# A change to a kernel

A Trainium2 kernel in raw Bass. Each change is traced through the code before it is run; then its result is given, and at the end why.

## The inputs

From the reference program:

~~~python
D_MODEL = 1024
BATCH = 1
SEQ = 256
DEPTH = 2
PLE_DIM = 256
ROPE_THETA = 500000.0
NORM_EPS = 1e-6
Q_BLOCK = 128
DA_HEADS = 4
DA_DQK = 64
DA_DV = 2 * DA_DQK
DA_ROT = DA_DQK // 4
SSD_HEADS = 8
SSD_HEADDIM = 64
SSD_DINNER = SSD_HEADS * SSD_HEADDIM
SSD_GROUPS = 2
SSD_DSTATE = 128
SSD_CONV = 4
SSD_CHUNK = 128
SSD_CONV_DIM = SSD_DINNER + 2 * SSD_GROUPS * SSD_DSTATE
GLA_HEADS = 4
GLA_DK = 64
GLA_DV = 128
GLA_GATE_RANK = 16
GLA_GATE_NORMALIZER = 16.0
GLA_CHUNK = 64
DA_WIDTH = DA_HEADS * DA_DV
GLA_WIDTH = GLA_HEADS * GLA_DV
MIX_WIDTH = DA_WIDTH + SSD_DINNER + GLA_WIDTH
D_FF = -(-8 * D_MODEL // (3 * 256)) * 256
IN_SIZES = (
    DA_HEADS * 2 * DA_DQK,
    DA_HEADS * 2 * DA_DQK,
    DA_WIDTH,
    SSD_DINNER,
    SSD_CONV_DIM,
    SSD_HEADS,
    GLA_HEADS * GLA_DK,
    GLA_HEADS * GLA_DK,
    GLA_WIDTH,
    GLA_WIDTH,
    GLA_GATE_RANK,
)
IN_COLS = sum(IN_SIZES)
IN_SPLITS = tuple(int(v) for v in np.cumsum(IN_SIZES)[:-1])
DEPTH_2 = 4
def setup_inputs(seed=0):
    out = dict(first_inputs(seed))
    for name, value in second_inputs(seed + 1).items():
        if name != "x":
            out[name + "_2"] = value
    return out
def setup_inputs(seed=0):
    import zlib
    import numpy as np
    out = dict(_drawn_inputs(seed))
    spreads = {}
    factors = {'da_q_norm': 5.793,
     'da_k_norm': 5.641,
     'da_lambda_q1': 4.074,
     'da_lambda_k2': 3.647,
     'da_sub_norm': 5.756,
     'ssd_conv_b': 2.928,
     'ssd_norm': 4.26,
     'gla_b_gate': 8.0,
     'gla_norm': 7.303,
     'ffn_norm': 3.312,
     'norm_gain_2': 7.431,
     'moba_qk_gain_2': 8.0,
     'swa_qk_gain_2': 8.0,
     'swa_sinks_2': 200.0}
    for name, (base, spread) in spreads.items():
        noise = np.random.default_rng([zlib.crc32(name.encode()), seed]).standard_normal(out[name].shape)
        drawn = base * np.exp(spread * noise) if base else spread * noise
        out[name] = __import__('jax').numpy.asarray(drawn.astype(out[name].dtype))
    for name, factor in factors.items():
        out[name] = (out[name] * factor).astype(out[name].dtype)
    return out
~~~

## The kernel

This version passes the check below. Parts that the changes do not touch are left out, as marked.

~~~python
import math
from contextlib import ExitStack
import numpy as np
import concourse.bass as bass
from concourse import mybir
F32 = mybir.dt.float32
F32R = mybir.dt.float32r
BF16 = mybir.dt.bfloat16
I32 = mybir.dt.int32
ALU = mybir.AluOpType
ACT = mybir.ActivationFunctionType
AX = mybir.AxisListType.X
P = 128
D = 1024
KT = D // P
S = 256
TT = S // P
FF = 2816
NF = FF // P
DEPTH = 2
DEPTH_2 = 4
# ... lines 22 to 27 left out
ADA_TILES = 6 * KT
TWO_PI_PARTS = (6.28125, 0.0019340515136718750, 1.2556659146e-06)
def constants():
# ... lines 31 to 33 left out
    ones = np.ones((P, P))
# ... lines 35 to 60 left out
    at, cols = {}, 0
    for name, a in parts.items():
        at[name] = (cols, cols + a.shape[1])
# ... lines 64 to 73 left out
SSD = dict.fromkeys("""ssd_conv ssd_u ssd_ln ssd_da ssd_act ssd_cum ssd_cumc ssd_xtok ssd_cb ssd_xe ssd_st
                       ssd_m ssd_stc ssd_y ssd_yg ssd_sq ssd_ss ssd_rs ssd_yn""".split(), 1) | dict(ssd_dif=2, ssd_dec=2)
GLA = dict.fromkeys("""gla_lr gla_pgk gla_u gla_ls gla_scan gla_ked gla_e gla_ev gla_dec gla_kee gla_tr gla_kt gla_att
                       gla_attm gla_states gla_st gla_o gla_sq gla_ss gla_rs gla_yn""".split(), 1)
# ... lines 78 to 84 stand in the diff
    if what == "down":
        return 3 * f + (4 if f < NF - 1 else 2) if isinstance(f, int) else 3 * f + 4
    if isinstance(f, int) and f == 0:
        return 0 if what == "gate" else 1
    return 3 * f - (1 if what == "gate" else 0)
def schedule():
    phases, at = [], {}
    def phase(kind, counts, **more):
        phases.append((kind, dict(at), more))
        for k, v in counts.items():
            at[k] = at.get(k, 0) + v
    def slots(base, uses):
        return {f"slot{base + n}": u for n, u in enumerate(uses)}
# ... lines 98 to 104 stand in the diff
            counts.update(w_high=2, **slots(SLOT_FF, [1, 1]))
        phase("norm", counts, split=split, **more)
    def attention(kind, n, **more):
# ... lines 108 to 114 stand in the diff
        counts = dict(silu_ready=NF, mid=NF, mid_high=NF, mid_ready=NF, up_done=NF, down_done=NF,
# ... lines 116 to 122 stand in the diff
        attention("da", 4, layer=l)
        for g in range(2):
            phase("ssd", dict(SSD, **slots(SLOT_MIX, [1] * 8), **slots(SLOT_SMALL, [1])), layer=l, g=g)
        for g in range(2):
# ... lines 127 to 143 stand in the diff
def two_stacks(nc, a, table_dram, cols, out):
    phases = schedule()
    ctx = ExitStack()
    with ctx:
        ctx.enter_context(nc.allow_non_contiguous_dma(reason="small parameters"))
        def sb(name, shape, dt=F32):
            return ctx.enter_context(nc.sbuf_tensor(name, shape, dt))
        const = sb("const", [P, table_dram.shape[1]])
        xT = sb("xT", [P, KT, S])
        hT = sb("hT", [P, KT, S])
        sqT = sb("sqT", [P, KT, S])
        x_rows = sb("x_rows", [P, TT, D])
        p_rows = sb("p_rows", [P, TT, 256])
        wslot = sb("wslot", [P, SLOT_SMALL, D])
        wsmall = sb("wsmall", [P, 4, 256])
        pcol = sb("pcol", [P, 4, P])
        ada_bias = pcol[:, 2:4, :]
# ... lines 161 to 172 left out
        c_act = sb("c_act", [P, KT])
        mod = sb("mod", [P, DEPTH_2, ADA_TILES])
        mod_gain = sb("mod_gain", [P, DEPTH_2, 2, KT])
# ... lines 176 to 178 left out
        rs = sb("rs", [P, S])
        head_work = sb("head_work", [P, 5, 512])
        sq2, rs2, qkn, qkc, qk = (head_work[:, n, :] for n in range(5))
# ... lines 182 to 195 left out
        sink_now = sb("sink_now", [P, 2])
        y_sb = sb("y_sb", [P, 512])
# ... lines 198 to 203 stand in the diff
        cum = sb("cum", [P, 8])
        xe = sb("xe", [P, 4, 64])
# ... lines 206 to 215 left out
        h_hi = sb("h_hi", [P, KT, S], F32R)
        h_lo = sb("h_lo", [P, KT, S], F32R)
        w_hi = sb("w_hi", [P, PART_DOWN + 1, D], F32R)
# ... lines 219 to 225 stand in the diff
        bank = ctx.enter_context(nc.psum_tensor("bank", [P, 4, 512], F32))
        names = sorted({k for _, at, _ in phases for k in at if not k.startswith(("slot", "extra", "high", "unit_done"))})
        sem = {k: ctx.enter_context(nc.semaphore(k)) for k in names}
        slot_full = [ctx.enter_context(nc.semaphore(f"slot_full{n}")) for n in range(N_SLOTS)]
        slot_used = [ctx.enter_context(nc.semaphore(f"slot_used{n}")) for n in range(N_SLOTS)]
        slot_high = [ctx.enter_context(nc.semaphore(f"slot_high{n}")) for n in range(SLOT_FF)]
        unit_done = [ctx.enter_context(nc.semaphore(f"unit_done{n}")) for n in range(SLOT_FF)]
# ... lines 233 to 235 left out
        consts_ready = ctx.enter_context(nc.semaphore("consts_ready"))
# ... lines 237 to 246 left out
        def C(name, lo=0, hi=None):
            b, e = cols[name]
            return const[:, b + lo:(e if hi is None else b + hi)]
        def B(n, lo=0, hi=512):
            return bank[:, n, lo:hi]
# ... lines 252 to 274 left out
        loads = [
            (pos_i[:, :], a["positions"][0:1, :].broadcast_to([P, S])),
            (rows(0, 0, 16), a["attn_norm"].rearrange(tiles, p=P)),
            (rows(0, 16, 32), a["ffn_norm"].rearrange(tiles, p=P)),
            (rows(0, 32, 96), a["norm_gain_2"].rearrange("l n (t p) -> (l n t) p", p=P)),
            (rows(0, CONV_B, C_ROW), a["ssd_conv_b"].rearrange(tiles, p=P)),
# ... lines 281 to 302 left out
        block = ctx.enter_context(nc.Block())
        @block.sync
        def _(sp):
            def unit(w, row_tiles, col, width=P):
                return w[0:row_tiles * P, bass.ds(col, width)].rearrange("(k p) c -> p k c", p=P)
            def mix_slot(n):
                return wslot[:, n, :].rearrange("p (k c) -> p k c", k=KT)
            def load(n, dst, src, uses):
                sp.wait_ge(slot_used[n], uses)
                sp.dma_start(dst, src).then_inc(slot_full[n], 16)
# ... lines 313 to 316 left out
            for kind, at, ph in phases:
# ... lines 318 to 380 left out
                elif kind == "ffn":
                    wg, wu, wd = ffn_weights(ph)
                    ada = ph["ada"]
                    g_s, u_s, d_s = SLOT_FF, SLOT_FF + 1, SLOT_FF + 2
                    def ada_unit(n, col, need):
                        src = a["ada_w_2"][ada][2 * P * n:2 * P * n + 2 * P, bass.ds(col, ADA_BLOCK)]
                        load(SLOT_ADA + n, wslot[:, SLOT_ADA + n, :].rearrange("p (j c) -> p j c", j=2),
                             src.rearrange("(j p) c -> p j c", p=P), need)
# ... lines 389 to 398 left out
                    with sp.Fori(0, NF // 2 - 1) as i:
                        cols = [sp.snap((2 * i + b) * P + P) for b in range(2)]
                        rows = [sp.snap((2 * i + b) * P) for b in range(2)]
                        need = [sp.snap(2 * i + (base[n] + n % 2 + 1)) for n in range(6)]
# ... lines 403 to 411 left out
                    if ada is not None:
                        for n in range(ADA_SLOTS):
                            ada_unit(n, (ADA_BLOCKS - 1) * ADA_BLOCK, ADA_BLOCKS - 1 + u[SLOT_ADA + n] + 1)
                elif kind == "ple":
# ... lines 416 to 425 stand in the diff
            sp.dma_start(out[0].rearrange("(t p) d -> p t d", p=P), x_rows[:, :, :]).then_inc(stored, 16)
            sp.wait_ge(stored, 16)
        @block.tensor
        def _(pe):
            for n in range(N_SLOTS):
                pe.sem_inc(slot_used[n], 1)
            def wk(n, k):
                return wslot[:, n, P * k:P * k + P]
            def feature_tile(n, dst, uses, at=None):
                pe.wait_ge(slot_full[n], uses)
                for k in range(KT):
                    if at is not None:
                        pe.wait_ge(sem["h_ready"], at + k + 1)
                    mm = pe.matmul(dst, wk(n, k), hT[:, k, :], start=(k == 0), stop=(k == KT - 1))
                mm.then_inc(slot_used[n], 1)
                return mm
            def token_tiles(n, dst, uses):
                pe.wait_ge(slot_full[n], uses)
                for t in range(TT):
                    for k in range(KT):
                        mm = pe.matmul(dst(t), hT[:, k, P * t:P * t + P], wk(n, k), start=(k == 0), stop=(k == KT - 1))
                mm.then_inc(slot_used[n], 1)
            def three(dst, w, cols, hi, lo, start, stop):
# ... lines 449 to 454 stand in the diff
                pe.wait_ge(slot_used[n], ready)
                for k in range(KT):
                    if first is not None:
# ... lines 458 to 471 stand in the diff
                return mm
            def clear_acc():
# ... lines 474 to 476 left out
            def add_out(n, y, tiles=range(KT), free=True):
                for m in tiles:
                    mm = pe.matmul(acc[:, m, :], wk(n, m), y, start=False, stop=False, skip_group_check=True)
                if free:
                    mm.then_inc(slot_used[n], 1)
            pe.wait_ge(consts_ready, 1)
# ... lines 483 to 492 left out
            def attention(ph, at, first_h):
# ... lines 494 to 529 left out
                def values(i):
# ... lines 531 to 534 left out
                    pe.wait_ge(consts_ready, 1)
                    for hh in range(heads):
                        c = slice(width * hh, width * hh + width)
                        pe.matmul(bank[c, y_bank, 0:256], v_sb[:, 0, c], pt[:, hh, 0:256], start=True, stop=False)
                        mm = pe.matmul(bank[c, y_bank, 128:256], v_sb[:, 1, c], pt[:, hh, 256:384], start=False, stop=True)
# ... lines 540 to 549 stand in the diff
                def out_sums(i):
                    pe.wait_ge(sem["y_sq"], g("y_sq") + i + 1)
                    pe.matmul(B(2, 0, 256), C("ones"), ysq[:, 0:256], start=True, stop=True).then_inc(sem["y_ss"], 1)
                def out(i):
                    pe.wait_ge(slot_used[3], g("slot3") + i + 2)
                    pe.wait_ge(sem["y_ready"], g("y_ready") + i + 1)
                    split_out(PART_DOWN).then_inc(unit_done[3], 1)
# ... lines 557 to 596 left out
            for kind, at, ph in phases:
# ... lines 598 to 602 left out
                            pe.wait_ge(sem["squares"], g("squares") + k // 2 + 1)
                        mm = pe.matmul(B(0, 0, 256), C("ones"), sqT[:, k, :], start=(k == 0), stop=(k == KT - 1))
                    mm.then_inc(sem["sumsq"], 1)
# ... lines 606 to 662 left out
                elif kind == "gla":
# ... lines 664 to 692 left out
                    for c in range(3):
                        t, r = c // 2, slice(64 * (c % 2), 64 * (c % 2) + 64)
                        for hh in range(2):
                            d = slice(64 * hh, 64 * hh + 64)
                            dst = bank[d, 3, 0:P] if c == 1 else bank[d, 2, 256 + 64 * c:384 + 64 * c]
# ... lines 698 to 713 left out
                    pe.matmul(B(2), C("ones"), ysq[:, :], start=True, stop=True).then_inc(sem["gla_ss"], 1)
# ... lines 715 to 718 left out
                elif kind == "ffn":
                    ada = ph["ada"]
                    def up(f, b, first=False):
                        for n in range(2):
                            s = SLOT_FF + n
                            pe.wait_ge(slot_used[s], g(f"slot{s}") + f + 1)
                            for k in range(KT):
                                if first and n == 0:
                                    pe.wait_ge(sem["h_parts"], g("h_parts") - KT + k + 1)
# ... lines 728 to 730 left out
                    def down(f, b):
                        s = SLOT_FF + 2
                        pe.wait_ge(slot_used[s], g(f"slot{s}") + f + 2)
                        pe.wait_ge(sem["mid_ready"], g("mid_ready") + f + 1)
                        for m in range(KT):
# ... lines 736 to 752 stand in the diff
                    up(0, 0, first=True)
                    two_chunks(0, None)
                    with pe.Fori(1, NF // 2 - 1) as i:
# ... lines 756 to 767 stand in the diff
                    for kk in range(2):
                        for t in range(TT):
                            mm = pe.transpose(B(2, 256 * kk + P * t, 256 * kk + P * t + P), p_rows[:, t, P * kk:P * kk + P], ident)
                    mm.then_inc(sem["ple_t"], 1)
                    pe.wait_ge(sem["x_ready"], g("x_ready"))
                    pe.wait_ge(sem["ple_tc"], g("ple_tc") + 1)
# ... lines 774 to 780 stand in the diff
                                           stop=(k == KT - 1))
                        mm.then_inc(slot_used[s], 1)
                        s = SLOT_SMALL + 2 + b
                        pe.wait_ge(slot_full[s], 16 * (g(f"slot{s}") + i + 1))
                        for k in range(2):
                            mm = pe.matmul(B(2 * b + 1, 0, 256), wsmall[:, 2 + b, P * k:P * k + P],
                                           qk[:, 256 * k:256 * k + 256], start=(k == 0), stop=(k == 1))
                        mm.then_inc(slot_used[s], 1)
                    for b in range(2):
                        ple_tile(0, b, False)
                    with pe.Fori(1, KT // 2) as i:
                        for b in range(2):
                            ple_tile(i, b, True)
                elif kind == "store":
# ... lines 795 to 800 left out
        def _(act):
# ... lines 802 to 805 left out
            def copy(dst, src):
                return act.activation(dst, src, ACT.Copy)
# ... lines 808 to 828 left out
            act.activation(c_act[:, :], pcol[:, 0, C_ROW:SSD_G], ACT.Silu).then_inc(cact_ready, 1)
            act.wait_ge(x_turned, 1)
            load_p(0)
            def mix_high(n, part, loads):
# ... lines 833 to 839 stand in the diff
                mix_full = lambda n, i: unit_loads(at, att, n, i)
                heads = 1 if att == "da" else 2
                def whole(i, prior, more=True):
                    if i is not None:
                        act.wait_ge(unit_done[1], g("unit_done1") + i + 1)
                        if att == "sb":
                            copy(qk[:, :], B(0)).then_inc(sem["qk_ready"], 1)
                        else:
                            act.activation(sq2[:, :], B(0), ACT.Square).then_inc(sem["qk_sq"], 1)
                    if prior is not None:
                        for hh in range(heads):
# ... lines 851 to 853 left out
                            else:
                                act.wait_ge(sem["p_tr"], g("p_tr") + heads * prior + hh + 1)
                                copy(pt[:, hh, :], bank[:, 2 + hh, 0:384]).then_inc(sem["pt_ready"], 1)
# ... lines 857 to 859 left out
                    if prior is not None:
                        act.wait_ge(sem["pv_done"], g("pv_done") + prior + 1)
                        if att == "da":
                            act.activation(ysq[:, 0:256], B(1, 0, 256), ACT.Square).then_inc(sem["y_sq"], 1)
# ... lines 864 to 870 stand in the diff
                        inverse_root(rs[:, :], B(2, 0, 256), P).then_inc(sem["y_rs"], 1)
                    if i is not None and more:
                        for n in range(2):
                            mix_high(n, n, mix_full(n, i + 1))
                    if prior is not None and att == "da":
                        act.wait_ge(sem["y_whole"], g("y_whole") + prior + 1)
                        copy(y_hi[:, 0:256], y_sb[:, 0:256]).then_inc(sem["y_high"], 1)
                    if i is None:
                        return
                    for hh in range(2):
# ... lines 881 to 883 left out
                        else:
# ... lines 885 to 887 left out
                            if att == "swa":
                                act.activation(esink[:, 2 * hh:2 * hh + 2], nmx[:, 2 * hh:2 * hh + 2], ACT.Exp,
                                               bias=sink_now[:, hh:hh + 1])
# ... lines 891 to 898 stand in the diff
                whole(0, None)
# ... lines 900 to 903 left out
            def high(n, part, loads):
                act.wait_ge(slot_full[n], loads)
                copy(w_hi[:, part, :], wslot[:, n, :]).then_inc(sem["w_high"], 1)
            for kind, at, ph in phases:
                g = lambda k: at.get(k, 0)
# ... lines 909 to 915 stand in the diff
                            high(SLOT_FF + n, n, 16 * (g(f"slot{SLOT_FF + n}") + 1))
                    for q in range(4):
                        act.wait_ge(sem["x_ready"], g("x_ready") - 3 + q)
                        act.activation(sqT[:, 2 * q:2 * q + 2, :], xT[:, 2 * q:2 * q + 2, :], ACT.Square)\
                           .then_inc(sem["squares"], 1)
# ... lines 921 to 929 stand in the diff
                    act.wait_ge(sem["ssd_u"], g("ssd_u") + 1)
# ... lines 931 to 934 left out
                    act.activation(dts[:, 3, :], dts[:, 2, :], ACT.Ln, bias=1.0).then_inc(sem["ssd_ln"], 1)
                    act.wait_ge(sem["ssd_conv"], g("ssd_conv") + 1)
                    act.activation(xbc[:, :, :], conv[:, :, :], ACT.Silu)
                    act.wait_ge(slot_used[5], g("slot5") + 2)
# ... lines 939 to 991 left out
                elif kind == "ple":
                    act.wait_ge(sem["ple_t"], g("ple_t") + 1)
                    if ph["layer"] + 1 < DEPTH:
                        load_p(ph["layer"] + 1)
                    copy(qk[:, :], B(2)).then_inc(sem["ple_tc"], 1)
# ... lines 997 to 1003 stand in the diff
        @block.vector
        def _(dve):
            def stt(out, x, scalar, y, op0=ALU.mult, op1=ALU.mult):
                return dve.scalar_tensor_tensor(out=out, in0=x, scalar=scalar, in1=y, op0=op0, op1=op1)
            dve.memset(zero[:, :], 0.0)
            dve.memset(epst[:, :], EPS)
            dve.memset(attm[:, :, :], 0.0).then_inc(consts_ready, 1)
            dve.wait_ge(x_turned, 1)
            for q in range(4):
                dve.tensor_copy(xT[:, 2 * q:2 * q + 2, :], acc[:, 2 * q:2 * q + 2, :]).then_inc(sem["x_ready"], 1)
            dve.wait_ge(params_turned, 1)
            for n, r in enumerate((P, N_B, 96, 96)):
                last = dve.tensor_copy(pcol[:, n, 0:r], B(0, P * n, P * n + r))
# ... lines 1017 to 1056 left out
            def attention(ph, at):
# ... lines 1058 to 1100 left out
                def whole(i, prior, more=True):
# ... lines 1102 to 1115 left out
                    if att == "sb":
# ... lines 1117 to 1127 left out
                        for hh in range(2):
                            dve.wait_ge(sem["sb_log"], g("sb_log") + 2 * i + hh + 1)
                            dve.tensor_tensor(sm[:, hh, :], sm[:, hh, :], pr[:, hh, :], ALU.add)
# ... lines 1131 to 1138 stand in the diff
                    dve.tensor_tensor(two(qkc[:, :]), two(qkn[:, :]), per_tile(cos, 2), ALU.mult)
                    dve.wait_ge(sem["qk_rot"], g("qk_rot") + i + 1)
                    dve.tensor_tensor(two(qk[:, :]), two(B(0)), per_tile(sin, 2), ALU.mult)
                    dve.drain()
                    dve.tensor_tensor(qk[:, :], qk[:, :], qkc[:, :], ALU.add).then_inc(sem["qk_ready"], 1)
# ... lines 1144 to 1152 left out
                    for hh in range(2):
# ... lines 1154 to 1160 left out
                            dve.tensor_scalar(nmx[:, 2 * hh:2 * hh + 2], mx[:, 2 * hh:2 * hh + 2], sink_now[:, hh:hh + 1],
                                              -1.0, ALU.max, ALU.mult).then_inc(sem["negmax"], 1)
# ... lines 1163 to 1175 stand in the diff
            for kind, at, ph in phases:
                g = lambda k: at.get(k, 0)
                if kind == "norm":
# ... lines 1179 to 1207 stand in the diff
                    l, gr = ph["layer"], ph["g"]
                    tile_of = (2 * gr, 2 * gr + 1, 4 + gr, 6 + gr)
                    wcol = lambda w, j: pcol[:, 1, 32 * l + 8 * w + tile_of[j]:32 * l + 8 * w + tile_of[j] + 1]
                    for half in range(2):
                        dve.wait_ge(slot_used[1 + 2 * half], g(f"slot{1 + 2 * half}") + 2)
                        for w in range(3, -1, -1):
                            for j in (2 * half, 2 * half + 1):
                                src = B(half, 256 * (j % 2), 256 * (j % 2) + 256)
                                if w == 3:
                                    cb = CONV_B + 8 * l + tile_of[j]
                                    last = dve.tensor_scalar(conv[:, j, :], src, wcol(3, j), pcol[:, 0, cb:cb + 1], ALU.mult, ALU.add)
                                else:
                                    lag = 3 - w
                                    last = stt(conv[:, j, lag:S], src[:, 0:S - lag], wcol(w, j), conv[:, j, lag:S], ALU.mult, ALU.add)
# ... lines 1222 to 1288 left out
                elif kind == "gla":
# ... lines 1290 to 1313 left out
                    for r in (0, 64):
                        view = lambda ap: ap[r:r + 64].rearrange("p h (t s) -> p h t s", t=TT)[:, :, :, r:r + 64]
                        tri = C("tri64")[r:r + 64].unsqueeze(1).unsqueeze(1).broadcast_to([64, 2, TT, 64])
                        last = dve.tensor_tensor(view(attm[:, :, :]), view(bank[:, 0:2, 0:256]), tri, ALU.mult)
# ... lines 1318 to 1326 left out
                    two = lambda ap: ap.rearrange("p (a s) -> p a s", a=2)
# ... lines 1328 to 1330 left out
                elif kind == "add":
                    last, freed = ph["last"]
                    done = slot_used[int(last[4:])] if last[:4] == "slot" else \
                        unit_done[int(last[9:])] if last[:4] == "unit" else sem[last]
                    dve.wait_ge(done, g(last) + freed)
                    for q in range(4):
                        if ph["gate"] is None:
                            last = dve.tensor_tensor(xT[:, 2 * q:2 * q + 2, :], xT[:, 2 * q:2 * q + 2, :],
                                                     acc[:, 2 * q:2 * q + 2, :], ALU.add)
                        else:
                            l, part = ph["gate"]
                            for m in (2 * q, 2 * q + 1):
                                last = stt(xT[:, m, :], acc[:, m, :], mod[:, l, 8 * part + m:8 * part + m + 1], xT[:, m, :],
                                           ALU.mult, ALU.add)
# ... lines 1345 to 1370 stand in the diff
                            for n, what in enumerate(("gate", "up")):
                                low(SLOT_FF + n, 2 * (1 - b) + n, count + split_index(what, f + 1))
                        dve.wait_ge(sem["silu_ready"], g("silu_ready") + f + 1)
                        dve.tensor_tensor(mid[:, b, :], silu_g[:, b, :], B(b, 256, 512), ALU.mult).then_inc(sem["mid"], 1)
                        low(SLOT_FF + 2, PART_DOWN, count + split_index("down", f))
                        dve.wait_ge(sem["mid_high"], g("mid_high") + f + 1)
# ... lines 1377 to 1383 stand in the diff
                        for b in range(2):
# ... lines 1385 to 1398 stand in the diff
                            s = SLOT_SMALL + 2 + b
                            dve.wait_ge(slot_used[s], g(f"slot{s}") + i + 2)
                            dve.wait_ge(sem["ple_s"], 2 * i + (g("ple_s") + b + 1))
                            dve.tensor_tensor(sqT[:, bass.ds(2 * i + b, 1), :], silu_g[:, b:b + 1, :], bank[:, 2 * b + 1:2 * b + 2, 0:256],
                                              ALU.mult).then_inc(sem["ple_d"], 1)
                    dve.drain()
                    for q in range(4):
                        dve.tensor_tensor(xT[:, 2 * q:2 * q + 2, :], xT[:, 2 * q:2 * q + 2, :], sqT[:, 2 * q:2 * q + 2, :],
                                          ALU.add).then_inc(sem["x_ready"], 1)
                elif kind == "store":
                    dve.wait_ge(x_turned, 2)
                    for t in range(TT):
                        last = dve.tensor_copy(x_rows[:, t, :], acc[:, 4 * t:4 * t + 4, :].rearrange("p m s -> p (m s)"))
# ... lines 1412 to 1434 left out
~~~

## The check

Each version is built for the chip and then run in the instruction-level simulator with its race detector on. The run must end, and the outputs must be finite and agree with the reference within bounds. A version can fail by a data race, a semaphore race, a deadlock, NaN or inf, wrong values, a read of memory that it has not written, or a refusal by the build. The simulator fills memory that was never written with NaN and refuses most reads of bytes that still belong to an earlier tile.

## Change 1, to the kernel above

~~~diff
--- before.py
+++ after.py
@@ -78,7 +78,7 @@
 ADA_SLOTS = 4
 ADA_BLOCK = ADA_SLOTS * P
 ADA_BLOCKS = 6 * D // ADA_BLOCK
-SLOT_MIX, SLOT_ADA, SLOT_FF, SLOT_SMALL = 0, 4, 8, 11
+SLOT_MIX, SLOT_PLE, SLOT_ADA, SLOT_FF, SLOT_SMALL = 0, 2, 4, 8, 11
 N_SLOTS = 15
 PART_DOWN = 4
 def split_index(what, f):
@@ -98,7 +98,11 @@
     def split(uses):
         return {f"{k}{n}": u for n, u in enumerate(uses) for k in ("slot", "high", "unit_done")}
     def norm(split="", **more):
-        counts = dict(squares=4, sumsq=1, rstd=1, h_ready=KT)
+        counts = dict(squares=4, sumsq=1, rstd=1)
+        if split != "ffn" or more["stack"] == 1:
+            counts.update(h_ready=KT)
+        if more["gain"][0] == "two":
+            counts.update(h_scaled=KT)
         if split:
             counts.update(h_high=KT, h_parts=KT)
         if split == "ffn":
@@ -108,7 +112,9 @@
         counts = {k: v * n for k, v in KINDS[kind].items()}
         if kind == "swa":
             counts.update(extra1=n, extra2=n)
-        phase("att", dict(counts, **split([n] * 4)), att=kind, n=n, **more)
+        counts.update(split([n] * 4))
+        counts.update(high2=0, unit_done2=0)
+        phase("att", counts, att=kind, n=n, **more)
     def add(**more):
         phase("add", dict(x_ready=4), **more)
     def ffn(ada=None, **more):
@@ -116,7 +122,9 @@
                       w_high=3 * NF - 2, **slots(SLOT_FF, [NF - 1, NF - 1, NF]))
         if ada is not None:
             counts.update(ada_sums=ADA_BLOCKS, **slots(SLOT_ADA, [ADA_BLOCKS] * ADA_SLOTS))
+        start = dict(at)
         phase("ffn", counts, ada=ada, **more)
+        return start
     phase("setup", dict(x_ready=4))
     for l in range(DEPTH):
         norm(gain=("attn", l), split="att", att="da")
@@ -127,17 +135,27 @@
             phase("gla", dict(GLA, **slots(SLOT_MIX, [1] * 8), **slots(SLOT_SMALL + 1, [1])), layer=l, g=g)
         add(gate=None, last=("slot7", 1))
         norm(gain=("ffn", l), split="ffn", layer=l, stack=1)
-        ffn(ada=l, layer=l, stack=1)
+        ada_at = ffn(ada=l, layer=l, stack=1)
         add(gate=None, last=("down_done", 0))
+        phase("ada_units", {}, ada=l, start=ada_at)
         phase("ple", dict(ple_t=1, ple_tc=1, ple_s=KT, ple_d=KT, x_ready=4,
-                          **slots(SLOT_SMALL + 2, [4] * 2), **slots(SLOT_MIX + 4, [4] * 2)), layer=l)
+                          **slots(SLOT_SMALL + 2, [4] * 2), **slots(SLOT_PLE, [4] * 2)), layer=l)
+        phase("ada_end", {}, ada=l, start=ada_at)
+    ada_at = None
     for l in range(DEPTH_2):
         kind = ("sb", "moba", "swa")[l % 3]
         norm(gain=("two", l, 0), split="att", att=kind)
+        if ada_at:
+            phase("ada_units", {}, ada=l + 1, start=ada_at)
         attention(kind, 8, layer=l)
+        if ada_at:
+            phase("ada_end", {}, ada=l + 1, start=ada_at)
         add(gate=(l, 2), last=("unit_done3", 0))
         norm(gain=("two", l, 1), split="ffn", layer=l, stack=2)
-        ffn(ada=l + 2 if l + 2 < DEPTH_2 else None, layer=l, stack=2)
+        ada = l + 2 if l + 2 < DEPTH_2 else None
+        ada_at = ffn(ada=ada, layer=l, stack=2)
+        if ada is None:
+            ada_at = None
         add(gate=(l, 5), last=("down_done", 0))
     phase("store", dict())
     return phases
@@ -198,6 +216,7 @@
         y_hi = sb("y_hi", [P, 512], F32R)
         y_lo = sb("y_lo", [P, 512], F32R)
         ysq = sb("ysq", [P, 512])
+        ada_part, ada_rows = qkc, ysq
         conv, xbc = (x_rows[:, n, :].rearrange("p (j s) -> p j s", j=4) for n in range(2))
         z_sb = sb("z_sb", [P, 2, S])
         dts = sb("dts", [P, 8, 8])
@@ -219,7 +238,6 @@
         w_lo = sb("w_lo", [P, PART_DOWN + 1, D], F32R)
         attm = sb("attm", [P, 2, S])
         st_sb = pt[:, 0, :]
-        ada_part, ada_rows = qkc, qkn
         zero = sb("zero", [1, 512], BF16)
         epst = sb("epst", [P, 1])
         acc = ctx.enter_context(nc.psum_tensor("acc", [P, KT, S], F32))
@@ -416,10 +434,10 @@
                     l = ph["layer"]
                     with sp.Fori(0, KT // 2) as i:
                         col = [sp.snap((2 * i + b) * P) for b in range(2)]
-                        need = [sp.snap(i + u[SLOT_MIX + 4 + b] + 1) for b in range(2)]
+                        need = [sp.snap(i + u[SLOT_PLE + b] + 1) for b in range(2)]
                         sneed = [sp.snap(i + u[SLOT_SMALL + 2 + b] + 1) for b in range(2)]
                         for b in range(2):
-                            load(4 + b, mix_slot(4 + b), unit(a["ple_w_gate"][l], KT, col[b]), need[b])
+                            load(SLOT_PLE + b, mix_slot(SLOT_PLE + b), unit(a["ple_w_gate"][l], KT, col[b]), need[b])
                             load(SLOT_SMALL + 2 + b, wsmall[:, 2 + b, :].rearrange("p (k c) -> p k c", k=2),
                                  unit(a["ple_w_proj"][l], 2, col[b]), sneed[b])
             sp.wait_ge(rows_ready, 1)
@@ -449,6 +467,13 @@
                 pe.matmul(dst, w_hi[:, w, cols], hi, start=start, stop=False, skip_group_check=True)
                 pe.matmul(dst, w_hi[:, w, cols], lo, start=False, stop=False, skip_group_check=True)
                 return pe.matmul(dst, w_lo[:, w, cols], hi, start=False, stop=stop, skip_group_check=True)
+            def ada_sum(at, block):
+                s = SLOT_ADA + ADA_SLOTS - 1
+                pe.wait_ge(slot_used[s], at.get(f"slot{s}", 0) + block + 2)
+                pe.wait_ge(consts_ready, 1)
+                for m in range(ADA_SLOTS):
+                    mm = pe.matmul(B(3, m, m + 1), ada_rows[:, P * m:P * m + P], C("ones", 0, 1), start=True, stop=True)
+                mm.then_inc(sem["ada_sums"], 1)
             def k_cols(k):
                 return slice(P * k, P * k + P)
             def split_tile(n, part, dst, ready, first=None):
@@ -458,14 +483,6 @@
                         pe.wait_ge(sem["h_parts"], first + k + 1)
                     mm = three(dst, part, k_cols(k), h_hi[:, k, :], h_lo[:, k, :], k == 0, k == KT - 1)
                 mm.then_inc(unit_done[n], 1)
-            def split_tokens(part, dst, t):
-                tok = slice(P * t, P * t + P)
-                for k in range(KT):
-                    c = k_cols(k)
-                    pe.matmul(dst, h_hi[:, k, tok], w_hi[:, part, c], start=(k == 0), stop=False)
-                    pe.matmul(dst, h_hi[:, k, tok], w_lo[:, part, c], start=False, stop=False)
-                    mm = pe.matmul(dst, h_lo[:, k, tok], w_hi[:, part, c], start=False, stop=(k == KT - 1))
-                return mm
             def split_out(part, y=slice(0, S)):
                 for m in range(KT):
                     mm = three(acc[:, m, :], part, k_cols(m), y_hi[:, y], y_lo[:, y], False, False)
@@ -540,10 +557,15 @@
                     mm.then_inc(sem["pv_done"], 1)
                 def proj_v(i, t):
                     if t == 0:
-                        pe.wait_ge(slot_used[2], g("slot2") + i + 2)
-                    mm = split_tokens(2, B(1, 256 + P * t, 384 + P * t), t)
+                        loads = 32 if att == "swa" else 16
+                        pe.wait_ge(slot_full[2], 16 * (g("slot2") + g("extra2")) + loads * (i + 1))
+                        if isinstance(i, int):
+                            pe.wait_ge(sem["h_ready"], g("h_ready"))
+                    for k in range(KT):
+                        mm = pe.matmul(B(1, 256 + P * t, 384 + P * t), hT[:, k, P * t:P * t + P], wk(2, k),
+                                       start=(k == 0), stop=(k == KT - 1))
                     if t == 1:
-                        mm.then_inc(unit_done[2], 1)
+                        mm.then_inc(slot_used[2], 1)
                 def norm_sums(i):
                     pe.wait_ge(sem["qk_sq"], g("qk_sq") + i + 1)
                     pe.matmul(B(2), C("halves"), sq2[:, :], start=True, stop=True).then_inc(sem["qk_ss"], 1)
@@ -736,17 +758,10 @@
                             mm = three(acc[:, m, :], PART_DOWN, slice(P * m, P * m + P), mid_hi[:, b, :], mid_lo[:, b, :],
                                        False, False)
                         mm.then_inc(sem["down_done"], 1)
-                    def ada_sum(block):
-                        s = SLOT_ADA + ADA_SLOTS - 1
-                        pe.wait_ge(slot_used[s], g(f"slot{s}") + block + 2)
-                        pe.wait_ge(consts_ready, 1)
-                        for m in range(ADA_SLOTS):
-                            mm = pe.matmul(B(3, m, m + 1), ada_rows[:, P * m:P * m + P], C("ones", 0, 1), start=True, stop=True)
-                        mm.then_inc(sem["ada_sums"], 1)
                     def two_chunks(i, block):
                         up(2 * i + 1, 1)
                         if block is not None and ada is not None:
-                            ada_sum(block)
+                            ada_sum(at, block)
                         down(2 * i, 0)
                         up(2 * i + 2, 0)
                         down(2 * i + 1, 1)
@@ -756,12 +771,15 @@
                         two_chunks(i, i - 1)
                     up(NF - 1, 1)
                     if ada is not None:
-                        ada_sum(NF // 2 - 2)
+                        ada_sum(at, NF // 2 - 2)
                     down(NF - 2, 0)
                     down(NF - 1, 1)
                     if ada is not None:
-                        for block in range(NF // 2 - 1, ADA_BLOCKS):
-                            ada_sum(block)
+                        ada_sum(at, NF // 2 - 1)
+                elif kind == "ada_end":
+                    if at.get("ple_d"):
+                        pe.wait_ge(sem["ple_d"], at["ple_d"])
+                    ada_sum(ph["start"], ADA_BLOCKS - 1)
                 elif kind == "ple":
                     l = ph["layer"]
                     pe.wait_ge(p_loaded, 16 * (l + 1))
@@ -774,7 +792,7 @@
                     def ple_tile(i, b, reused):
                         if reused:
                             pe.wait_ge(sem["ple_d"], 2 * i + (g("ple_d") + b - 1))
-                        s = SLOT_MIX + 4 + b
+                        s = SLOT_PLE + b
                         pe.wait_ge(slot_full[s], 16 * (g(f"slot{s}") + i + 1))
                         for k in range(KT):
                             mm = pe.matmul(B(2 * b, 0, 256), wk(s, k), xT[:, k, :], start=(k == 0),
@@ -833,7 +851,7 @@
                 act.wait_ge(slot_full[n], loads)
                 copy(w_hi[:, part, :], wslot[:, n, :]).then_inc(slot_high[n], 1)
             def unit_loads(at, att, n, i):
-                return 16 * (at.get(f"slot{n}", 0) + at.get(f"extra{n}", 0)) + (32 if att == "swa" and n in (1, 2) else 16) * (i + 1)
+                return 16 * (at.get(f"slot{n}", 0) + at.get(f"extra{n}", 0)) + (32 if att == "swa" and n == 1 else 16) * (i + 1)
             def attention(ph, at):
                 att = ph["att"]
                 g = lambda k: at.get(k, 0)
@@ -864,7 +882,7 @@
                         else:
                             copy(y_hi[:, 0:256], B(3, 0, 256)).then_inc(sem["y_high"], 1)
                     if i is not None:
-                        act.wait_ge(unit_done[2], g("unit_done2") + i + 1)
+                        act.wait_ge(slot_used[2], g("slot2") + i + 2)
                         copy(v_sb[:, :, 0:P], B(1, 256, 512).rearrange("p (t d) -> p t d", t=TT)).then_inc(sem["v_copied"], 1)
                     if prior is not None and att == "da":
                         act.wait_ge(sem["y_ss"], g("y_ss") + prior + 1)
@@ -891,8 +909,6 @@
                             act.activation(pr[:, hh, 128:384], sm[:, hh, 128:384], ACT.Exp,
                                            bias=nmx[:, 2 * hh + 1:2 * hh + 2],
                                            accum_out=sums[:, 2 * hh + 1:2 * hh + 2]).then_inc(sem["exps"], 1)
-                    if more:
-                        mix_high(2, 2, mix_full(2, i + 1))
                     if prior is not None:
                         act.wait_ge(unit_done[3], g("unit_done3") + i)
                     mix_high(3, PART_DOWN, mix_full(3, i))
@@ -909,7 +925,7 @@
                 if kind == "norm":
                     act.preload_act_table_set(LN_EXP)
                     if ph["split"] == "att":
-                        for n in range(3):
+                        for n in range(2):
                             mix_high(n, n, unit_loads(at, ph["att"], n, 0))
                     if ph["split"] == "ffn":
                         for n in range(2):
@@ -921,9 +937,16 @@
                     act.wait_ge(sem["sumsq"], g("sumsq") + 1)
                     inverse_root(rs[:, :], B(0, 0, 256), D).then_inc(sem["rstd"], 1)
                     if ph["split"]:
+                        gain = ph["gain"]
                         for k in range(KT):
-                            act.wait_ge(sem["h_ready"], g("h_ready") + k + 1)
-                            copy(h_hi[:, k, :], hT[:, k, :]).then_inc(sem["h_high"], 1)
+                            if gain[0] == "two":
+                                act.wait_ge(sem["h_scaled"], g("h_scaled") + k + 1)
+                                c = 24 * gain[2] + k
+                                ins = act.activation(h_hi[:, k, :], sqT[:, k, :], ACT.Identity, bias=mod[:, gain[1], c:c + 1])
+                            else:
+                                act.wait_ge(sem["h_ready"], g("h_ready") + k + 1)
+                                ins = copy(h_hi[:, k, :], hT[:, k, :])
+                            ins.then_inc(sem["h_high"], 1)
                 elif kind == "att":
                     attention(ph, at)
                 elif kind == "ssd":
@@ -997,7 +1020,7 @@
                     act.preload_act_table(ACT.Sigmoid)
                     with act.Fori(0, KT // 2) as i:
                         for b in range(2):
-                            s = SLOT_MIX + 4 + b
+                            s = SLOT_PLE + b
                             act.wait_ge(slot_used[s], g(f"slot{s}") + i + 2)
                             act.activation(silu_g[:, b, :], B(2 * b, 0, 256), ACT.Sigmoid)\
                                .then_inc(sem["ple_s"], 1)
@@ -1131,8 +1154,6 @@
                             dve.drain()
                             dve.tensor_tensor(lb[:, hh, :], lb[:, hh, :], sm[:, hh, :], ALU.subtract)
                             dve.tensor_tensor(sm[:, hh, :], sm[:, hh, :], C("past"), ALU.mult).then_inc(sem["sb_spm"], 1)
-                        if more:
-                            mix_low(2, 2, i + 1)
                         return
                     dve.drain()
                     two = lambda ap: ap.rearrange("p (a s) -> p a s", a=2)
@@ -1163,13 +1184,31 @@
                         else:
                             dve.tensor_scalar(nmx[:, 2 * hh:2 * hh + 2], mx[:, 2 * hh:2 * hh + 2], -1.0, None,
                                               ALU.mult).then_inc(sem["negmax"], 1)
-                    if more:
-                        mix_low(2, 2, i + 1)
                 whole(0, None)
                 with dve.Fori(0, ph["n"] - 2) as j:
                     whole(j + 1, j)
                 whole(ph["n"] - 1, ph["n"] - 2, more=False)
                 whole(None, ph["n"] - 1)
+            def ada_unit(at, ada, i, n, waits):
+                s = SLOT_ADA + n
+                for j in range(2):
+                    k = 2 * n + j
+                    dve.drain()
+                    if j == 0:
+                        dve.wait_ge(slot_full[s], 16 * (at.get(f"slot{s}", 0) + i + 1))
+                    w, c = wslot[:, s, ADA_BLOCK * j:ADA_BLOCK * j + ADA_BLOCK], c_act[:, k:k + 1]
+                    if k == 0:
+                        last = dve.tensor_scalar(ada_part[:, :], w, c, None, ALU.mult)
+                    else:
+                        if k == KT - 1 and waits:
+                            ada_store(at, ada, i - 1)
+                        last = stt((ada_rows if k == KT - 1 else ada_part)[:, :], w, c, ada_part[:, :], ALU.mult, ALU.add)
+                last.then_inc(slot_used[s], 1)
+            def ada_store(at, ada, block):
+                dve.wait_ge(sem["ada_sums"], at.get("ada_sums", 0) + block + 1)
+                c = ADA_SLOTS * block
+                dve.tensor_tensor(mod[:, ada, bass.ds(c, ADA_SLOTS)], B(3, 0, ADA_SLOTS),
+                                  ada_bias[:, ada // 2, bass.ds(48 * (ada % 2) + c, ADA_SLOTS)], ALU.add)
             def low(n, part, count):
                 dve.wait_ge(sem["w_high"], count)
                 dve.tensor_tensor(w_lo[:, part, :], wslot[:, n, :], w_hi[:, part, :], ALU.subtract).then_inc(slot_used[n], 1)
@@ -1179,29 +1218,30 @@
                     gain = ph["gain"]
                     w = gain_of(gain)
                     if ph["split"] == "att":
-                        for n in range(3):
+                        for n in range(2):
                             low_of(n, n, g(f"high{n}") + 1)
                     if ph["split"] == "ffn":
                         for n in range(2):
                             low(SLOT_FF + n, n, g("w_high") + n + 1)
                     dve.wait_ge(sem["rstd"], g("rstd") + 1)
                     shifted = gain[0] == "two"
+                    shift = lambda k: mod[:, gain[1], 24 * gain[2] + k:24 * gain[2] + k + 1]
                     def h_low(k):
                         dve.wait_ge(sem["h_high"], g("h_high") + k + 1)
-                        dve.tensor_tensor(h_lo[:, k, :], hT[:, k, :], h_hi[:, k, :], ALU.subtract).then_inc(sem["h_parts"], 1)
-                    if shifted:
+                        if shifted:
+                            ins = stt(h_lo[:, k, :], sqT[:, k, :], shift(k), h_hi[:, k, :], ALU.add, ALU.subtract)
+                        else:
+                            ins = dve.tensor_tensor(h_lo[:, k, :], hT[:, k, :], h_hi[:, k, :], ALU.subtract)
+                        ins.then_inc(sem["h_parts"], 1)
+                    for k in range(KT + 2):
+                        if k < KT:
+                            stt((sqT if shifted else hT)[:, k, :], xT[:, k, :], w[:, k:k + 1], rs[:, :])\
+                                .then_inc(sem["h_scaled" if shifted else "h_ready"], 1)
+                        if k >= 2:
+                            h_low(k - 2)
+                    if shifted and ph["split"] == "att":
                         for k in range(KT):
-                            stt(sqT[:, k, :], xT[:, k, :], w[:, k:k + 1], rs[:, :])
-                        dve.drain()
-                    for k in range(KT + 2):
-                        if k < KT and shifted:
-                            c = 24 * gain[2] + k
-                            dve.tensor_scalar(hT[:, k, :], sqT[:, k, :], mod[:, gain[1], c:c + 1], None, ALU.add)\
-                               .then_inc(sem["h_ready"], 1)
-                        elif k < KT:
-                            stt(hT[:, k, :], xT[:, k, :], w[:, k:k + 1], rs[:, :]).then_inc(sem["h_ready"], 1)
-                        if k >= 2 and ph["split"]:
-                            h_low(k - 2)
+                            dve.tensor_scalar(hT[:, k, :], sqT[:, k, :], shift(k), None, ALU.add).then_inc(sem["h_ready"], 1)
                 elif kind == "att":
                     attention(ph, at)
                 elif kind == "ssd":
@@ -1345,26 +1385,6 @@
                         last.then_inc(sem["x_ready"], 1)
                 elif kind == "ffn":
                     ada = ph["ada"]
-                    def ada_unit(i, n, waits):
-                        s = SLOT_ADA + n
-                        for j in range(2):
-                            k = 2 * n + j
-                            dve.drain()
-                            if j == 0:
-                                dve.wait_ge(slot_full[s], 16 * (g(f"slot{s}") + i + 1))
-                            w, c = wslot[:, s, ADA_BLOCK * j:ADA_BLOCK * j + ADA_BLOCK], c_act[:, k:k + 1]
-                            if k == 0:
-                                last = dve.tensor_scalar(ada_part[:, :], w, c, None, ALU.mult)
-                            else:
-                                if k == KT - 1 and waits:
-                                    ada_store(i - 1)
-                                last = stt((ada_rows if k == KT - 1 else ada_part)[:, :], w, c, ada_part[:, :], ALU.mult, ALU.add)
-                        last.then_inc(slot_used[s], 1)
-                    def ada_store(block):
-                        dve.wait_ge(sem["ada_sums"], g("ada_sums") + block + 1)
-                        c = ADA_SLOTS * block
-                        dve.tensor_tensor(mod[:, ada, bass.ds(c, ADA_SLOTS)], B(3, 0, ADA_SLOTS),
-                                          ada_bias[:, ada // 2, bass.ds(48 * (ada % 2) + c, ADA_SLOTS)], ALU.add)
                     def step(f, b, i, more=True, waits=True):
                         count = g("w_high") - 1
                         if more:
@@ -1377,7 +1397,7 @@
                         dve.tensor_tensor(mid_lo[:, b, :], mid[:, b, :], mid_hi[:, b, :], ALU.subtract).then_inc(sem["mid_ready"], 1)
                         if ada is not None:
                             for n in range(2 * b, 2 * b + 2):
-                                ada_unit(i, n, waits)
+                                ada_unit(at, ada, i, n, waits)
                     for b in range(2):
                         step(b, b, 0, waits=False)
                     with dve.Fori(1, NF // 2 - 1) as i:
@@ -1385,14 +1405,17 @@
                             step(2 * i + b, b, i)
                     step(NF - 2, 0, NF // 2 - 1)
                     step(NF - 1, 1, NF // 2 - 1, more=False)
-                    if ada is not None:
-                        for n in range(ADA_SLOTS):
-                            ada_unit(ADA_BLOCKS - 1, n, True)
-                        ada_store(ADA_BLOCKS - 1)
-                        dve.drain()
-                        for n in range(2):
-                            c = 32 + 8 * (2 * ada + n)
-                            stt(mod_gain[:, ada, n, :], mod[:, ada, 8 + 24 * n:16 + 24 * n], 1.0, pcol[:, 0, c:c + 8], ALU.add, ALU.mult)
+                elif kind == "ada_units":
+                    for n in range(ADA_SLOTS):
+                        ada_unit(ph["start"], ph["ada"], ADA_BLOCKS - 1, n, True)
+                elif kind == "ada_end":
+                    ada = ph["ada"]
+                    ada_store(ph["start"], ada, ADA_BLOCKS - 1)
+                    dve.drain()
+                    for n in range(2):
+                        c = 32 + 8 * (2 * ada + n)
+                        stt(mod_gain[:, ada, n, :], mod[:, ada, 8 + 24 * n:16 + 24 * n], 1.0, pcol[:, 0, c:c + 8], ALU.add, ALU.mult)
+                    dve.drain()
                 elif kind == "ple":
                     with dve.Fori(0, KT // 2) as i:
                         for b in range(2):
~~~

### Trace

1. Hunks in order.
 - `SLOT_PLE = 2` added; PLE gate weights move from slots 4, 5 to 2, 3 (schedule, SP, PE, ACT).
 - `norm` counts: `h_ready` dropped for the stack 2 ffn norm; new `h_scaled=KT` for gain "two".
 - `attention` counts: `high2=0, unit_done2=0`.
 - `ffn` returns its start counts; new phases `ada_units` and `ada_end` surround `ple` (stack 1) or the next attention (stack 2).
 - `ada_rows` moves from `qkn` to `ysq`; `ada_part` stays `qkc`.
 - PE: `ada_sum` hoisted, writing bank 3 columns 0..3; `split_tokens` removed; `proj_v` reads `hT` and `wslot[:, 2]`; block 11's sum moves to `ada_end`.
 - ACT: no high part for unit 2, `v_sb` copy waits `slot_used[2]`, `h_hi` from `sqT` plus shift.
 - DVE: `mix_low(2, ...)` removed, `ada_unit`/`ada_store` hoisted, norm rewritten, last ada block moved to the new phases.

2. Names and counts. Is each new semaphore created? `names` excludes the prefixes slot, extra, high and unit_done; `h_scaled` begins with none of these, so it exists. `more["stack"]` is evaluated only when split is "ffn", and both such calls pass `stack`. Closed.

3. `proj_v`. With `g("slot2")` = s, `slot_used[2]` starts at 1, and PE adds one per unit at t == 1. ACT waits `g("slot2") + i + 2`: at i=0, s+2 equals 1+s+1. At i=7, s+9 equals 1+s+8. PE waits `16*(slot2+extra2) + loads*(i+1)`, with 32 for swa, whose second load is counted by `extra2`. For the first integer i, `h_ready` is waited in full, and the norm before every attention counts it (split "att"). Later units read the same `hT`. SP's attention loop is left out, but the per-unit increment count of slot 2 stays one.

4. Norm, gain "two". DVE writes `sqT[k]` with `h_scaled`; ACT waits `h_scaled + k + 1`, writes `h_hi[k]` and increments `h_high`; DVE waits `h_high` before reading `sqT[k]` for `h_lo`. That chain also covers the same-engine read-after-write that the Trainium skill says a drain gap alone does not make safe on VectorE. At k=0 the wait is base+1, at k=7 base+8, with `h_low(7)` at loop index 9. For attention, `hT` is written afterwards from `sqT`, each of whose tiles has passed that chain. Is `sqT` still being read by the sum of squares when overwritten? DVE waits `rstd`, which follows `sumsq`, so no.

5. Stack 2 ffn norm writes no `hT` and counts no `h_ready`. `up` reads `h_parts` from `h_hi`/`h_lo`, so a wait on the missing count does not appear.

6. Ada counts. NF=22, ADA_BLOCKS=12. PE in ffn: `Fori(1, 10)` sums blocks 0..8, then 9, then 10; block 11 in `ada_end`. DVE in ffn does units i=0..10; `ada_units` does i=11. `ada_sum(start, 11)` waits `slot_used[7] >= base+13`: initial 1 plus base plus 12 units. `ada_store(10)` inside unit (11, n=3) waits `ada_sums >= base+11`, which blocks 0..10 supply. `ada_store(11)` waits base+12. The counts reach their values; there is no cycle, since PE's sum in ffn needs no unit from `ada_units`.

7. Contents of `ada_rows`. Between `ada_units` and `ada_end`, does anything overwrite `ysq`? PLE uses `qk`, `silu_g`, `sqT` and banks; the printed attention write of `ysq` is under `att == "da"`, while the surrounded attentions are moba (l=1) and swa (l=2). Up to `ada_end`, `qkc` is rewritten only by DVE, when block 11 has already left it. No printed overwrite.

8. Bank 3 in `ada_end`. PE waits `ple_d` in full, so every DVE read of bank 3 in PLE precedes the new sum. In stack 2 the last `split_out` waits `y_ready`, following the reads of y. DVE then stores block 11 before its next norm work, and later PE attention work waits `h_parts`. That end is ordered.

9. Bank 3 at the other end: is DVE's read in `ada_units` ordered before PLE's writes? The order is ffn, add, ada_units, ple. DVE's add does `last.then_inc(sem["x_ready"], 1)` four times and only then enters `ada_units`. There, for n=3, j=1, k=7, `ada_store(at, ada, 10)` reads `B(3, 0, ADA_SLOTS)`, columns 0..3 of bank 3 on all partitions.
 PE skips `add` and `ada_units`. In PLE it waits `p_loaded`, transposes into bank 2, waits `x_ready >= g("x_ready")`, which is satisfied by the add, then `ple_tc`, which ACT gives after `ple_t`. `ple_tile(0, 0, False)` fills banks 0 and 1; `ple_tile(0, 1, False)` fills bank 2 and then `B(2 * b + 1, 0, 256)`, bank 3 columns 0..255. With reused False there is no `ple_d` wait.

10. Could the remaining waits supply that edge? `ple_tile(0, 1)` waits `slot_full[3]` and `slot_full[14]`. SP issues these loads after waiting `slot_used[3]` and `slot_used[14]`, whose previous increments belong to earlier uses, none in `ada_units`. SP's earlier wait in program order, the last `ada_unit(n, ..., 11 + u + 1)`, needs `slot_used[7] >= base+12`, the end of DVE unit i=10. That unit's own store was of block 9, so block 10's store is later. The `ada_sums` wait points from PE to DVE, the wrong direction. ACT's `ple_tc` depends on no DVE work in `ada_units`.
 Previously units i=11 and both stores stood in DVE's ffn phase, before the add's `x_ready`, so PE's `x_ready` wait covered them. Moving them behind the add removed the edge.

11. Consequence. PE's write of bank 3 and DVE's read of columns 0..3 have no happens-before path. In time, DVE has about seven 512-element operations before the read, while PE has a gate tile, a projection and another gate tile of matmuls, so values may well survive; but a detector working on ordering sees the pair regardless. The Trainium skill also warns that a TensorE write and a VectorE read in one bank and quadrant collide and that nothing arbitrates. The first instance is layer 0's PLE.

12. The stack 2 counterpart: the scores of moba and swa follow `qk_ready` from DVE, issued after `ada_units`, so the printed dependency chain covers later bank 3 uses; some PE lines there are left out.

13. Weighing: counts, names and the norm chains close; deadlock is not indicated, and the arithmetic is equivalent apart from plain fp32 matmuls for v. The unordered bank 3 pair of steps 9 and 10 is present on every schedule as a missing edge. The forecast is a reported data race on PSUM bank 3 between `ada_store` of block 10 and the first odd PLE tile's projection.

Verdict before the run: it fails with a data race (chance of passing: 13 in 100).

### Result

The version failed with a data race.

~~~text
PsumBankConflict: PSUM bank conflict (core 0): PE WRITE(bank) and the earlier DVE READ(bank) both use PSUM bank 7, partitions 0-31, and nothing orders them: the earlier instruction is DVE instruction #520 and engine PE is only synchronized with DVE instructions through #512.
Prior Instruction I-9741 : DVE TensorTensor wait:S[ada_sums]>=11 out=[dt.float32@mod_set+40:[[192, 128], [1, 4]]] in=[dt.float32@bank_set+1536:[[2048, 128], [1, 4]], dt.float32@pcol_set+296:[[512, 128], [1, 4]]] op=AluOpType.add 
Current Instruction I-2506 :  PE Matmult wait:S[slot_full14]>=16 out=[dt.float32@bank_set+1536:[[2048, 128], [1, 256]]] in=[dt.float32@head_work_set+2048:[[2560, 128], [1, 256]], dt.float32@wsmall_set+768:[[1024, 128], [1, 128]]] start_tensor_calc=True stop_tensor_calc=False tile_size=(128, 128) tile_position=(0, 0) 
~~~

## Trying a fix

Steps 9 and 10 found it: DVE #520, waiting `ada_sums>=11`, is `ada_store` of block 10; the PE Matmult waiting `slot_full14>=16` is `ple_tile(0, 1, False)`; PSUM bank 7 is `bank[:, 3]`. PE, synchronized only through #512, needs a wait on unit 11's `slot_used[7]`.

~~~diff
--- before.py
+++ after.py
@@ -806,4 +806,7 @@
                         mm.then_inc(slot_used[s], 1)
                     for b in range(2):
+                        if b == 1:
+                            s = SLOT_ADA + ADA_SLOTS - 1
+                            pe.wait_ge(slot_used[s], g(f"slot{s}") + 1)
                         ple_tile(0, b, False)
                     with pe.Fori(1, KT // 2) as i:
~~~

After ffn, `g("slot7")` is base+12, so the wait is for base+13: the initial 1 plus twelve units. Unit 11's closing `stt` gives it, after the bank 3 read. That unit needs only `ada_sums` base+11 and a load issued before PLE, so no cycle appears. The final sum already waits for this value. The risk is a second fault the first hid, in the new norm or around stack 2 attention, where lines are missing. Chance of passing: 80 in 100.

The patched version passed the check.

The run confirms that a PE wait for `slot_used[7]` at base+13 gives the missing edge, in the simulator; the patched version was not run on a chip. It cures the fault with one wait. It stands before the whole of `ple_tile(0, 1, False)`, so it also holds back that tile's gate matmuls into bank 2, which the fault did not touch, and it waits for unit 11's closing `stt` after the store; `ple_tile(0, 0, False)` stays free.

## Why change 1 failed

The deciding rule is on the Trainium skill's page "PSUM — Partial Sum Buffer": a TensorE write and a VectorE read of one bank and quadrant need a semaphore between them. Before the change the store stood in DVE's ffn phase, ahead of the add, so PE's `x_ready` wait covered it. Per that page hardware does not arbitrate, so a chip could collide or read overwritten sums; not run.

The trace in hindsight. The forecast of a data race was right, and by the true cause. Steps 9 and 10 decided it: they named the block 10 store, the first odd PLE tile and the lost `x_ready` cover. The counts recompute: blocks 0 to 10 summed in ffn, `slot_used[7]` at base+13 after unit 11 and base+12 after unit 10, and seven operations before the store. Step 11's remark that values may survive is untested. The patched version keeps the `h_scaled` chain, the plain `hT` projection and `ada_end`, so the check objects to none of them. Steps 3, 7, 8 and 12 rested partly on left-out lines. Step 12's stack 2 doubt is settled for the simulator only, since the patch adds no wait there.

To carry over. When a PSUM read moves behind the increment that the next writer of that bank waits for, retrace every wait of that writer up to its first write in the bank. A semaphore that orders the write before the read gives no edge back.
